# A change to a kernel

A Trainium2 kernel in raw Bass. Each change is traced through the code before it is run; then its result is given, and at the end why.

## The inputs

From the reference program:

~~~python
D_MODEL = 1024
BATCH = 1
SEQ = 1024
DEPTH = 1
SB_HEADS = 8
SB_HEAD_DIM = D_MODEL // SB_HEADS
SB_WIDTH = SB_HEADS * SB_HEAD_DIM
SB_BLOCK = 128
HG_HEADS = 8
HG_KEY_DIM = 128
HG_VAL_DIM = D_MODEL // HG_HEADS
HG_KEY_WIDTH = HG_HEADS * HG_KEY_DIM
HG_VAL_WIDTH = HG_HEADS * HG_VAL_DIM
HG_CHUNK = 64
N_BRANCHES = 2
RMS_EPS = 1e-6
IN_WIDTHS = (SB_WIDTH, SB_WIDTH, SB_WIDTH, SB_WIDTH,
             HG_KEY_WIDTH, HG_KEY_WIDTH, HG_VAL_WIDTH, HG_VAL_WIDTH,
             N_BRANCHES * D_MODEL)
IN_WIDTH = sum(IN_WIDTHS)
kernel_name = "hybrid_stickbreak_hgrn2_gated"
_drawn_inputs = setup_inputs
def setup_inputs(seed: int = 0) -> dict:
    key = jax.random.key(seed)
    ks = jax.random.split(key, 11)
    f32 = jnp.float32
    x = jax.random.normal(ks[0], (BATCH, SEQ, D_MODEL), f32)
    norm_g = 1.0 + 0.02 * jax.random.normal(ks[1], (DEPTH, D_MODEL), f32)
    w_in = jax.random.normal(ks[2], (DEPTH, D_MODEL, IN_WIDTH), f32) * D_MODEL ** -0.5
    b_gate = 0.1 * jax.random.normal(ks[3], (DEPTH, N_BRANCHES * D_MODEL), f32)
    lb_logits = 0.5 * jax.random.normal(ks[4], (DEPTH + 1, HG_HEADS, HG_KEY_DIM), f32)
    hg_norm_g = 1.0 + 0.02 * jax.random.normal(ks[5], (DEPTH, HG_HEADS, HG_VAL_DIM), f32)
    w_sb_proj = jax.random.normal(ks[6], (DEPTH, SB_WIDTH, D_MODEL), f32) * SB_WIDTH ** -0.5
    w_hg_proj = jax.random.normal(ks[7], (DEPTH, HG_VAL_WIDTH, D_MODEL), f32) * HG_VAL_WIDTH ** -0.5
    w_out = jax.random.normal(ks[8], (DEPTH, D_MODEL, D_MODEL), f32) * D_MODEL ** -0.5
    final_norm_g = 1.0 + 0.02 * jax.random.normal(ks[9], (D_MODEL,), f32)
    return {"x": x, "norm_g": norm_g, "w_in": w_in, "b_gate": b_gate, "lb_logits": lb_logits,
            "hg_norm_g": hg_norm_g, "w_sb_proj": w_sb_proj, "w_hg_proj": w_hg_proj,
            "w_out": w_out, "final_norm_g": final_norm_g}
def setup_inputs(seed=0):
    import zlib
    import numpy as np
    out = dict(_drawn_inputs(seed))
    spreads = {}
    factors = {'norm_g': 4.786,
     'b_gate': 4.224,
     'lb_logits': 3.246,
     'hg_norm_g': 8.0,
     'final_norm_g': 2.849}
    for name, (base, spread) in spreads.items():
        noise = np.random.default_rng([zlib.crc32(name.encode()), seed]).standard_normal(out[name].shape)
        drawn = base * np.exp(spread * noise) if base else spread * noise
        out[name] = __import__('jax').numpy.asarray(drawn.astype(out[name].dtype))
    for name, factor in factors.items():
        out[name] = (out[name] * factor).astype(out[name].dtype)
    return out
~~~

## The kernel

This version passes the check below. Parts that the changes do not touch are left out, as marked.

~~~python
from contextlib import ExitStack
import concourse.bass as bass
from concourse import mybir
F32 = mybir.dt.float32
F32R = mybir.dt.float32r
I32 = mybir.dt.int32
ACT = mybir.ActivationFunctionType
ALU = mybir.AluOpType
P = 128
D = 1024
S = 1024
KT = D // P
NT = S // P
HEADS = 8
HALF = S // 2
QUAD = KT // 2
# ... lines 17 to 23 left out
IDENT_MADE = 2
EARLIER_MADE = 8
CONSTANTS = EARLIER_MADE + 2 * MASKED
# ... lines 27 to 37 stand in the diff
QK_PAIR, VZ_PAIR, QF_PAIR, IZ_PAIR, GATE_PAIR = range(5)
N_HEAD_PAIRS = HEADS * len(HEAD_PAIRS)
N_GATE_PANELS = 2 * D // P
# ... lines 41 to 43 left out
PAIR_POINTS = 2 * PRODUCTS
# ... lines 45 to 58 left out
OUT_COLUMNS = (2, 3, 0, 1, 4, 5, 6, 7)
# ... lines 60 to 71 left out
def need(engine, semaphore, value):
    if isinstance(value, int) and value <= 0:
        return
# ... lines 75 to 81 stand in the diff
    with ctx:
        def sem(name):
            return ctx.enter_context(nc.semaphore(name))
        KB = 1024
        BLOCK = 4 * KB
        BASE = (nc.sbuf_base + 31) // 32 * 32
        def place(name, offset, free, dt=F32):
            return nc.alloc_sbuf_tensor_at(name, [P] + list(free), dt, offset=BASE + offset)
# ... lines 90 to 100 stand in the diff
        b_hi = place("b_hi", W + 8 * KB, [PRODUCTS, QUAD, P], F32R)
        b_lo = place("b_lo", W + 22 * KB, [PRODUCTS, QUAD, P], F32R)
        b_sum = place("b_sum", W + 22 * KB, [PRODUCTS, QUAD, P])
# ... lines 104 to 107 left out
        def block_at(i):
            return REST + i * BLOCK + (32 if i > 12 else 0) + (32 if i > 14 else 0)
        u2 = place("u2", block_at(0), [HALF])
        u3 = place("u3", block_at(0) + 2 * KB, [HALF])
        z_out = place("z_out", block_at(1), [S])
        v_tok = place("v_tok", block_at(2), [NT, P])
        k_hi = place("k_hi", block_at(3), [S], F32R)
        k_lo = place("k_lo", block_at(4), [S], F32R)
        k_raw = place("k_raw", block_at(4), [S])
        q_hi = place("q_hi", block_at(5), [S], F32R)
        q_lo = place("q_lo", block_at(6), [S], F32R)
        q_raw = place("q_raw", block_at(6), [S])
# ... lines 120 to 136 left out
        turn_in = place("turn_in", block_at(15), [S])
        scT = place("scT", block_at(16), [S])
        qk_lo = place("qk_lo", block_at(16), [S], F32R)
        at = block_at(17)
        ident = place("ident", at, [P])
# ... lines 142 to 160 stand in the diff
            return block_at(5 + 2 * e + part) if e < 6 else (2 * (e - 6) + part) * BLOCK
        def tiles(name, of, dt=F32):
# ... lines 163 to 188 left out
        banks = ctx.enter_context(nc.psum_tensor("banks", [P, 8, HALF], F32))
        pj = [banks[:, 0, :], banks[:, 1, :]]
        hb = banks[:, 4:6, :].rearrange("p a n -> p (a n)")
        turned = banks[:, 6, :]
# ... lines 193 to 199 stand in the diff
        rms_x = sem("rms_x")
        rstd_ready = sem("rstd_ready")
        xn_ready = sem("xn_ready")
# ... lines 203 to 211 stand in the diff
        w_loaded = sem("w_loaded")
        other_loaded = sem("other_loaded")
        raw_sum = sem("raw_sum")
        hi_ready = sem("hi_ready")
        w_ready = sem("w_ready")
        product_done = sem("product_done")
        block_taken = sem("block_taken")
        first_taken = sem("first_taken")
        p1_copied = sem("p1_copied")
        c12_step = sem("c12_step")
        k_hi_ready = sem("k_hi_ready")
        q_hi_ready = sem("q_hi_ready")
        qk_split = sem("qk_split")
# ... lines 225 to 297 left out
        def halfs(t, b):
            return t[:, b * HALF:(b + 1) * HALF]
        def quarter(t, i):
            return t[:, i * S // 4:(i + 1) * S // 4]
        def flat(t):
            return t[:, :, :].rearrange("p k n -> p (k n)")
        def part_of(b, s):
            return b[:, s, :, :].rearrange("p k e -> p (k e)")
# ... lines 306 to 312 stand in the diff
            return osb_in[e], 32
        def ohg_loads(e):
# ... lines 315 to 320 stand in the diff
        def out_bank(g):
            return banks[:, (g + 2) % 8, :]
# ... lines 323 to 325 left out
            return wo_hi[:, column - 4, :, :], wo_lo[:, column - 4, :, :]
        @block.sync
# ... lines 328 to 339 stand in the diff
                load_pair(4 * h + pair, [group * D + h * P for group in HEAD_PAIRS[pair]])
            def load_gate_pair(g):
                if g == 1:
                    sp.wait_ge(qk_done, 8 * HEADS)
# ... lines 344 to 347 left out
                raw, loaded, _ = gate_raw(g)
# ... lines 349 to 369 left out
            def store_gate(g, i):
                sp.wait_ge(gate_made[i], g + 1)
                sp.dma_start(gate_d[2 * g + i], gate_out[i][:, :]).then_inc(gate_stored[i], 16)
            def load_panel(t, source, first):
                if isinstance(t, int) and t < 2:
                    sp.wait_ge(raw_sum, 4 * (N_PAIRS - 1))
                else:
# ... lines 377 to 394 stand in the diff
            with sp.Fori(0, HEADS - 2) as i:
                step(i + 1, True)
                load_head_pair(i + 2, 0)
# ... lines 398 to 440 left out
        def _(pool):
# ... lines 442 to 475 left out
            pool.wait_ge(const_made, made)
            def tt(dst, a, b, op):
                return nc.gpsimd.tensor_tensor(dst, a, b, op)
            def split(n, order, s, raw):
                place_in = order.index(s) + 1
# ... lines 481 to 487 stand in the diff
                pool.wait_ge(raw_sum, 4 * n + RAW_T5)
                tt(t2[:, :, :].rearrange("p k e -> p (k e)"), raw_block(1, 1, raw), part_of(b_sum, P5), ALU.subtract).then_inc(raw_sum, 1)
            def sum_t4(n, raw=w_raw):
                pool.wait_ge(raw_sum, 4 * n + RAW_T6)
                tt(part_of(b_sum, P4), raw_block(1, 0, raw), t2[:, :, :].rearrange("p k e -> p (k e)"), ALU.subtract).then_inc(raw_sum, 1)
# ... lines 493 to 515 stand in the diff
                sum_t7(n, raw)
                split(n, SPLIT_ORDER, P7, part_of(b_sum, P7))
                freed(n, P5)
# ... lines 519 to 524 left out
                split(n, SPLIT_ORDER, P2, raw_block(1, 0, raw))
                freed(n, P3)
                split(n, SPLIT_ORDER, P3, raw_block(1, 1, raw))
# ... lines 528 to 536 stand in the diff
                pool.wait_ge(panel_hi, t + 1)
                nc.gpsimd.tensor_tensor(lo, w_raw[:, t % 2, :, :], hi.bitcast(F32), ALU.subtract).then_inc(panel_ready, 1)
            for t in range(HG_PANEL0 + KT - 1):
                if t < 2:
                    pool.wait_ge(product_done, PRODUCTS * (N_PAIRS - 1) + (P7 if t == 0 else P2) + 1)
                split_panel(t, w_hi[:, t % 2, :, :], w_lo[:, t % 2, :, :])
            for e in range(KT):
                if e == 2:
                    split_panel(LAST_HG_PANEL, w_hi[:, 1, :, :], w_lo[:, 1, :, :])
                hi, lo = out_weights(OUT_COLUMNS[e])
                split_panel(out_panel(e), hi, lo)
        @block.scalar
        def _(act):
            def copy(dst, src):
                return nc.scalar.activation(dst, src, ACT.Copy)
            act.wait_ge(const_made, IDENT_MADE)
            nc.scalar.activation(square_dump[:, 0:P], ident[:, :], ACT.Sqrt).then_inc(ss_done, 1)
            def norm_tiles(first, n):
                for i in range(first, first + n):
                    act.wait_ge(x_in[i], 16)
                    act.wait_ge(ss_done, i + 1)
                    nc.scalar.activation(square_dump[:, :], x_tok[:, i, :], ACT.Square,
                                         accum_out=rstd[:, i:i + 1]).then_inc(ss_done, 1)
                    act.wait_ge(ss_done, i + 2)
                    nc.scalar.activation(rstd[:, i:i + 1], rstd[:, i:i + 1], ACT.Sqrt, scale=1.0 / D, bias=EPS).then_inc(rms_x, 1)
            def raw_operand(s, raw=w_raw):
                return {P1: raw_block(0, 0, raw), P2: raw_block(1, 0, raw), P3: raw_block(1, 1, raw), P4: part_of(b_sum, P4),
# ... lines 564 to 607 stand in the diff
                act.wait_ge(product_done, PRODUCTS * n + 1)
                act.wait_ge(block_taken, 5 * n - 2)
                copy(u3[:, :], pair_bank(pair, P1)).then_inc(p1_copied, 1)
            def pair_point(pair, n, p, next_raw=(), last=False):
                if p == 1:
                    split(n, P4)
                    copy_p1(pair, n)
                following = {6: P1, 7: P7, 9: P6, 10: P5, 11: P2, 12: P3}
                if p in following and not last:
                    split(n + 1, following[p], *next_raw)
# ... lines 618 to 671 left out
            def high_part(h, i):
                hi, raw, made = ((qk_hi, scT, 1), (pair_hi, pair_raw, 2), (quad_hi, quad_raw, 4))[i]
# ... lines 674 to 676 left out
                nc.scalar.activation(hi[:, :], raw[:, :], ACT.Copy, scale=float(P)).then_inc(part_hi, 1)
            def first_half(h, attend):
                a = h - 1
# ... lines 680 to 688 stand in the diff
                    if u == PAIR_POINTS + 9:
                        act.wait_ge(product_done, PRODUCTS * n + P2 + 1)
                        need(act, tok_done, 4 * h)
# ... lines 692 to 701 left out
            def second_half(h):
                for u in range(POINTS):
# ... lines 704 to 731 left out
                    if u == 15:
                        act.wait_ge(block_taken, 5 * (4 * h + 2) + 5)
                        act.wait_ge(first_taken, 4 * h + 3)
                        need(act, hg_norm, h)
                        nc.scalar.activation(scT[:, :], hq[:, :], ACT.Sigmoid).then_inc(hq_sig, 1)
                    if u in FINISH_AT:
# ... lines 738 to 746 stand in the diff
                second_half(i + 1)
            def make_gate(g, i, cols, src):
                return nc.scalar.activation(gate_out[i][:, cols], src, ACT.Sigmoid, bias=bg[:, 2 * g + i:2 * g + i + 1])
            def finish_gate(g):
                act.wait_ge(block_taken, 5 * (N_HEAD_PAIRS + g) + 5)
# ... lines 752 to 857 left out
            for i in range(NT):
# ... lines 859 to 862 left out
                nc.scalar.activation(rstd[:, i:i + 1], rstd[:, i:i + 1], ACT.Sqrt, scale=1.0 / D, bias=left_ss[:, i:i + 1]).then_inc(res_rms, 1)
        @block.vector
        def _(dve):
# ... lines 866 to 873 stand in the diff
                    v.tensor_scalar(x_tok[:, i, :], x_tok[:, i, :], rstd[:, i:i + 1], None, ALU.mult).then_inc(xn_ready, 1)
            def low_part(s, k, g, made):
# ... lines 876 to 905 stand in the diff
            def take(n, taken, products, dst, bank, other):
                dve.wait_ge(product_done, PRODUCTS * n + products)
                if taken:
                    dve.wait_ge(block_taken, 5 * n + taken)
                tt(dst, bank, other, ALU.add).then_inc(block_taken, 1)
            def take_u2(pair, n):
                dve.wait_ge(p1_copied, n + 1)
                take(n, 0, P6 + 1, u2[:, :], pair_bank(pair, P6), u3[:, :])
            def take_u3(pair, n):
                take(n, 1, P7 + 1, u3[:, :], pair_bank(pair, P7), u2[:, :])
            def take_c22(pair, n, h=None):
                second = {QK_PAIR: k_raw, VZ_PAIR: z_out, QF_PAIR: forget, IZ_PAIR: z_out}
                if pair < GATE_PAIR:
                    dst = second[pair]
                else:
                    dst = gate_out[1]
                if pair == VZ_PAIR:
                    need(dve, z_stored, 32 * h)
                if pair == IZ_PAIR:
                    dve.wait_ge(z_stored, 32 * h + 16)
                take(n, 2, P5 + 1, halfs(dst, 1), pair_bank(pair if pair < GATE_PAIR else n, P5), u3[:, :])
            def take_c12(pair, n):
                dst = (k_raw, z_out, forget, z_out, gate_out[1])[pair]
                take(n, 3, P3 + 1, halfs(dst, 0), pair_bank(pair if pair < GATE_PAIR else n, P3), u2[:, :])
# ... lines 930 to 940 left out
            def k_low(h):
                dve.wait_ge(k_hi_ready, h + 1)
                tt(k_lo[:, :], k_raw[:, :], k_hi[:, :].bitcast(F32), ALU.subtract).then_inc(qk_split, 1)
            def q_low(h):
                dve.wait_ge(q_hi_ready, h + 1)
                tt(q_lo[:, :], q_raw[:, :], q_hi[:, :].bitcast(F32), ALU.subtract).then_inc(qk_split, 1)
# ... lines 947 to 1105 left out
            def second_half(h, attended_before):
# ... lines 1107 to 1128 left out
                take_c22(IZ_PAIR, n + 1, h)
                prepare_quads(h)
                low_products(h, 1)
# ... lines 1132 to 1160 stand in the diff
                first_half(i + 1, 4 * i + 4, (QK_PAIR, VZ_PAIR), True)
                second_half(i + 1, True)
            dve.wait_ge(pv_done, 8 * HEADS)
            dve.wait_ge(z_stored, 32 * HEADS)
# ... lines 1165 to 1278 left out
        def _(pe):
            mm = nc.tensor.matmul
            pe.wait_ge(const_made, IDENT_MADE)
# ... lines 1282 to 1291 stand in the diff
                return last
            def product_waits(n, s):
                if s == P1:
                    pe.wait_ge(w_ready, PRODUCTS * n + 1)
# ... lines 1296 to 1312 left out
            def project(parity, n, p):
                s = p // 2
                if p % 2 == 0:
                    product_waits(n, s)
                last = multiply(pair_bank(parity, s), s, range(2 * (p % 2), 2 * (p % 2) + 2), s <= P5)
                if p % 2 == 1:
                    last.then_inc(product_done, 1)
            def tile(t, n):
                return t[:, n * P:(n + 1) * P]
            def turn_tokens():
                for bank, first in ((attended, 0), (turned, 4)):
                    for i in range(4):
                        last = nc.tensor.transpose(tile(bank, i), tile(turn_in, first + i), ident[:, :])
                    last.then_inc(tok_done, 1)
# ... lines 1327 to 1332 stand in the diff
                bank, n_banks, m = score_banks(j)
                for c in range(n_banks):
                    for z, (q, k) in enumerate(((q_hi, k_hi), (q_hi, k_lo), (q_lo, k_hi))):
                        last = mm(banks[:, bank + c, 0:m], tile(q, j), k[:, c * m:(c + 1) * m], start=z == 0, stop=z == 2)
# ... lines 1337 to 1436 left out
            def first_half(h):
                for u in range(POINTS):
                    pair = u // PAIR_POINTS
                    project(pair, 4 * h + pair, u % PAIR_POINTS)
                    hg_pieces(h - 1, u)
            def second_half(h):
                for u in range(POINTS):
# ... lines 1444 to 1450 left out
                        attend_sb(h, PV_AT[u])
                    if u in TURN_AT and not turned_first(*TURN_AT[u]):
# ... lines 1453 to 1487 stand in the diff
                second_half(i + 1)
            for g in range(N_GATE_PAIRS):
                for p in range(PAIR_POINTS):
# ... lines 1491 to 1552 left out
~~~

## The check

Each version is built for the chip and then run in the instruction-level simulator with its race detector on. The run must end, and the outputs must be finite and agree with the reference within bounds. A version can fail by a data race, a semaphore race, a deadlock, NaN or inf, wrong values, a read of memory that it has not written, or a refusal by the build. The simulator fills memory that was never written with NaN and refuses most reads of bytes that still belong to an earlier tile.

## Change 1, to the kernel above

~~~diff
--- before.py
+++ after.py
@@ -27,11 +27,12 @@
 SB_Q, SB_K, SB_V, SB_Z, HG_Q, HG_F, HG_I, HG_Z, GATES = range(9)
 P1, P6, P7, P5, P2, P3, P4 = range(7)
 PRODUCTS = 7
-FIRST_ORDER = (P1, P2, P4, P5, P7, P6, P3)
+SECOND_ORDER = (P1, P2, P4, P7, P6, P5, P3)
 PAIR_BANKS = ((0, 1, 2, 3), (1, 0, 3, 2))
-FIRST_BANKS = {P1: 0, P2: 1, P4: 4, P5: 3, P7: 2, P6: 5, P3: 6}
+SECOND_BANKS = {P1: 4, P2: 5, P4: 6, P7: 7, P6: 2, P5: 4, P3: 3}
 SPLIT_ORDER = (P1, P7, P6, P5, P2, P3, P4)
-FIRST_SPLIT_ORDER = (P1, P2, P4, P5, P7, P6, P3)
+FIRST_BLOCKS = ((0, 0), (1, 0), (0, 1), (1, 1))
+SECOND_SPLIT_ORDER = (P1, P2, P4, P5, P3, P7, P6)
 SPLITS_BEFORE = {s: max(SPLIT_ORDER.index(t) for t in range(s + 1)) + 1 for s in range(PRODUCTS)}
 RAW_T7, RAW_T5, RAW_T6, RAW_T4 = range(1, 5)
 HEAD_PAIRS = ((SB_Q, SB_K), (SB_V, SB_Z), (HG_Q, HG_F), (HG_I, HG_Z))
@@ -75,7 +76,9 @@
     engine.wait_ge(semaphore, value)
 def products_before(n, s):
     if isinstance(n, int) and n == 0:
-        return FIRST_ORDER.index(s) + 1
+        return PRODUCTS
+    if isinstance(n, int) and n == 1:
+        return PRODUCTS + SECOND_ORDER.index(s) + 1
     return PRODUCTS * n + s + 1
 def build(nc, x, norm_g, w_in, b_gate, lb_logits, hg_norm_g, w_sb, w_hg, w_out, final_g, out):
     ctx = ExitStack()
@@ -90,11 +93,13 @@
         OPERAND = 16 * KB
         a_hi = [place(f"a_hi{s}", s * OPERAND, [QUAD, HALF], F32R) for s in range(PRODUCTS)]
         a_lo = [place(f"a_lo{s}", s * OPERAND + 8 * KB, [QUAD, HALF], F32R) for s in range(PRODUCTS)]
+        raw_a11 = place("raw_a11", P7 * OPERAND, [QUAD, HALF])
+        raw_s3 = place("raw_s3", P7 * OPERAND + 8 * KB, [QUAD, HALF])
+        raw_a21 = place("raw_a21", P5 * OPERAND, [QUAD, HALF])
         raw_s1 = place("raw_s1", P5 * OPERAND + 8 * KB, [QUAD, HALF])
-        raw_a11 = place("raw_a11", P7 * OPERAND + 8 * KB, [QUAD, HALF])
-        raw_a22 = place("raw_a22", P6 * OPERAND + 8 * KB, [QUAD, HALF])
-        raw_a12 = place("raw_a12", P3 * OPERAND + 8 * KB, [QUAD, HALF])
-        raw_a21 = place("raw_a21", P3 * OPERAND, [QUAD, HALF])
+        raw_s2 = place("raw_s2", P6 * OPERAND + 8 * KB, [QUAD, HALF])
+        a21_hi = place("a21_hi", P3 * OPERAND, [QUAD, HALF], F32R)
+        a21_lo = place("a21_lo", P3 * OPERAND + 8 * KB, [QUAD, HALF], F32R)
         W = PRODUCTS * OPERAND
         w_raw = place("w_raw", W, [2, KT, P])
         w_other = place("w_other", W + 38 * KB + 3 * BLOCK, [2, KT, P])
@@ -142,19 +147,23 @@
         mean_w = place("mean_w", at + 512, [P], F32R)
         level_mask = place("level_mask", at + 1024, [MASKED, P // 2])
         at += 1024 + MASKED * 256
-        ng = place("ng", at, [KT])
-        lb = place("lb", at + 32, [HEADS])
-        one_m_lb = place("one_m_lb", at + 64, [HEADS])
-        hgn = place("hgn", at + 96, [HEADS])
-        bg = place("bg", at + 128, [N_GATE_PANELS])
+        small = place("small", at, [6 * KT])
+        ng, lb_low, lb_high, hgn, bg = (small[:, i * KT:(i + n) * KT] for i, n in ((0, 1), (1, 1), (2, 1), (3, 1), (4, 2)))
         chunk_total = place("chunk_total", at + 192, [NT])
         left_ss = place("left_ss", at + 192, [NT])
         rstd = place("rstd", at + 224, [NT])
-        lb_in = place("lb_in", at + 256, [2, HEADS])
+        lb = place("lb", at + 256, [HEADS])
+        one_m_lb = place("one_m_lb", at + 288, [HEADS])
         earlier = place("earlier", at + 320, [P], F32R)
         ident_r = place("ident_r", at + 832, [P], F32R)
         x_tok = place("x_tok", block_at(3), [NT, D])
         earlier_raw = place("earlier_raw", block_at(11), [P])
+        small_rows = place("small_rows", block_at(11) + 512, [P])
+        first_b = {rows_panel: [place(f"first_b{i}_{part}", block_at(at_block) + j * 2 * KB, [QUAD, P], F32R) for j, part in enumerate(("hi", "lo"))]
+                   for i, (rows_panel, at_block) in enumerate((((0, 0), 0), ((1, 0), 15), ((1, 1), 12)))}
+        raw_a12 = place("raw_a12", block_at(13), [QUAD, HALF])
+        raw_s4 = raw_a12
+        first_out = place("first_out", block_at(1), [4, HALF])
         square_dump = place("square_dump", block_at(16), [D])
         gate_out = [place("gate_out0", block_at(1), [S]), place("gate_out1", block_at(2), [S])]
         def own_tile(e, part):
@@ -193,7 +202,11 @@
         attended = banks[:, 7, :]
         x_in = [sem(f"x_in{i}") for i in range(NT)]
         small_in = sem("small_in")
-        ng_in = sem("ng_in")
+        small_turned = sem("small_turned")
+        small_ready = sem("small_ready")
+        first_panel = [sem("first_panel0"), sem("first_panel1")]
+        first_copied = sem("first_copied")
+        first_rows_done = sem("first_rows_done")
         const_made = sem("const_made")
         rounded = sem("rounded")
         ss_done = sem("ss_done")
@@ -203,9 +216,14 @@
         xT_done = sem("xT_done")
         a_hi_ready = sem("a_hi_ready")
         a_ready = sem("a_ready")
+        a2_hi_ready = sem("a2_hi_ready")
+        a2_ready = sem("a2_ready")
         a_raw_ready = sem("a_raw_ready")
         a_back = sem("a_back")
-        a_sum = sem("a_sum")
+        s3_made = sem("s3_made")
+        s2_made = sem("s2_made")
+        s1_made = sem("s1_made")
+        s4_made = sem("s4_made")
         s_hi_ready = sem("s_hi_ready")
         s_ready = sem("s_ready")
         lb_step = sem("lb_step")
@@ -306,7 +324,7 @@
         def raw_block(rows, panel, raw=w_raw):
             return raw[:, panel, rows * QUAD:(rows + 1) * QUAD, :].rearrange("p k e -> p (k e)")
         def gate_raw(g):
-            return (w_raw, w_loaded, 32 * (N_HEAD_PAIRS + 1 + g // 2)) if g % 2 == 0 else (w_other, other_loaded, 32 * (g // 2 + 1))
+            return (w_raw, w_loaded, 32 * (N_HEAD_PAIRS + g // 2)) if g % 2 == 0 else (w_other, other_loaded, 32 * (g // 2 + 1))
         def by_rows(w):
             return w.rearrange("(k p) e -> p k e", p=P)
         def osb_loads(e):
@@ -315,6 +333,8 @@
             return ohg_in[e % 2], 32 * (e // 2 + 1)
         def xT_bank(g):
             return banks[:, g if g < KT else 2 + (g - KT) % 6, :]
+        def first_weights(rows, panel):
+            return (b_hi[:, P6, :, :], b_lo[:, P6, :, :]) if (rows, panel) == (0, 1) else first_b[rows, panel]
         def pair_bank(n, s):
             r1, r6, r7, r5 = PAIR_BANKS[n % 2]
             return banks[:, {P1: r1, P6: r6, P7: r7, P5: r5, P2: r1, P3: r5, P4: r7}[s], :]
@@ -328,12 +348,16 @@
         def _(sp):
             def load_x(i):
                 sp.dma_start(x_tok[:, i, :], x[0, i * P:(i + 1) * P, :]).then_inc(x_in[i], 16)
-            def load_small(dst, src):
-                sp.dma_start(dst, src).then_inc(small_in, 16)
+            def load_small(row, n, src):
+                sp.dma_start(small_rows[row:row + n, :], src).then_inc(small_in, 16)
             def load_pair(n, columns):
                 if isinstance(n, int) and n == 1:
                     sp.wait_ge(w_ready, PRODUCTS)
-                need(sp, raw_sum, 4 * n)
+                elif isinstance(n, int) and n == 2:
+                    sp.wait_ge(raw_sum, 4 * n)
+                    sp.wait_ge(w_ready, PRODUCTS + SECOND_SPLIT_ORDER.index(P3) + 1)
+                else:
+                    sp.wait_ge(raw_sum, 4 * n)
                 for i in range(2):
                     sp.dma_start(w_raw[:, i, :, :], by_rows(w_in[0])[:, :, bass.ds(columns[i], P)]).then_inc(w_loaded, 16)
             def load_head_pair(h, pair):
@@ -377,18 +401,18 @@
                     sp.wait_ge(panel_ready, t - 1)
                 sp.dma_start(w_raw[:, t % 2, :, :],
                              by_rows(source)[:, :, bass.ds(first, P)]).then_inc(panel_loaded[t % 2], 16)
-            for i in range(NT // 2):
+            load_x(0)
+            load_small(0, KT, norm_g[0].rearrange("(k p) -> k p", p=P))
+            load_small(KT, KT, lb_logits[0])
+            load_small(2 * KT, KT, lb_logits[1])
+            load_small(3 * KT, KT, hg_norm_g[0])
+            load_small(4 * KT, 2 * KT, b_gate[0].rearrange("(k p) -> k p", p=P))
+            for i in range(1, NT // 2):
                 load_x(i)
-            with nc.allow_non_contiguous_dma(reason="gains and biases, one value to a partition"):
-                sp.dma_start(ng[:, :], norm_g[0].rearrange("(k p) -> p k", p=P)).then_inc(ng_in, 16)
-            load_head_pair(0, 0)
+            for i in range(2):
+                sp.dma_start(w_raw[:, i, :, :], by_rows(w_in[0])[:, :, HEAD_PAIRS[0][i] * D:HEAD_PAIRS[0][i] * D + P]).then_inc(first_panel[i], 16)
             for i in range(NT // 2, NT):
                 load_x(i)
-            with nc.allow_non_contiguous_dma(reason="gains and biases, one value to a partition"):
-                load_small(lb_in[:, 0, :], lb_logits[0].rearrange("h p -> p h"))
-                load_small(lb_in[:, 1, :], lb_logits[1].rearrange("h p -> p h"))
-                load_small(hgn[:, :], hg_norm_g[0].rearrange("h p -> p h"))
-                load_small(bg[:, :], b_gate[0].rearrange("(k p) -> p k", p=P))
             step(0, False)
             load_head_pair(1, 0)
             store_z(0, 3, hz_d)
@@ -481,7 +505,7 @@
                 pool.wait_ge(hi_ready, PRODUCTS * n + place_in)
                 tt(part_of(b_lo, s), raw, part_of(b_hi, s).bitcast(F32), ALU.subtract).then_inc(w_ready, 1)
             def sum_t7(n, raw=w_raw):
-                tt(part_of(b_sum, P7), raw_block(1, 1, raw), raw_block(0, 1, raw), ALU.subtract).then_inc(raw_sum, 1)
+                tt(part_of(b_sum, P7), raw_block(0, 1, raw), raw_block(1, 1, raw), ALU.subtract).then_inc(raw_sum, 1)
             def sum_t5(n, raw=w_raw):
                 tt(part_of(b_sum, P5), raw_block(0, 1, raw), raw_block(0, 0, raw), ALU.subtract).then_inc(raw_sum, 1)
             def sum_t6(n, raw=w_raw):
@@ -493,23 +517,33 @@
             def freed(n, s):
                 pool.wait_ge(product_done, products_before(n - 1, s))
             t2_flat = t2[:, :, :].rearrange("p k e -> p (k e)")
-            pool.wait_ge(w_loaded, 32)
-            split(0, FIRST_SPLIT_ORDER, P1, raw_block(0, 0))
-            split(0, FIRST_SPLIT_ORDER, P2, raw_block(1, 0))
-            sum_t7(0)
-            sum_t5(0)
-            sum_t6(0)
-            sum_t4(0)
-            split(0, FIRST_SPLIT_ORDER, P4, part_of(b_sum, P4))
-            split(0, FIRST_SPLIT_ORDER, P5, part_of(b_sum, P5))
+            for i, (rows, panel) in enumerate(FIRST_BLOCKS):
+                pool.wait_ge(hi_ready, i + 1)
+                hi, lo = first_weights(rows, panel)
+                tt(lo.rearrange("p k e -> p (k e)"), raw_block(rows, panel), hi.rearrange("p k e -> p (k e)").bitcast(F32),
+                   ALU.subtract).then_inc(w_ready, 1 if i < 3 else 4)
             for i, (dst, s) in enumerate(((raw_a11, P1), (raw_a12, P2))):
                 pool.wait_ge(a_ready, QUAD * (i + 1))
                 tt(flat(dst), flat(a_hi[s]).bitcast(F32), flat(a_lo[s]).bitcast(F32), ALU.add).then_inc(a_back, 1)
-            split(0, FIRST_SPLIT_ORDER, P7, part_of(b_sum, P7))
-            split(0, FIRST_SPLIT_ORDER, P6, t2_flat)
-            split(0, FIRST_SPLIT_ORDER, P3, raw_block(1, 1))
+            def second_split(s, raw):
+                split(1, SECOND_SPLIT_ORDER, s, raw)
+            pool.wait_ge(w_loaded, 32)
+            second_split(P1, raw_block(0, 0))
+            second_split(P2, raw_block(1, 0))
+            tt(part_of(b_sum, P5), raw_block(0, 1), raw_block(0, 0), ALU.subtract).then_inc(raw_sum, 5)
+            pool.wait_ge(raw_sum, 5)
+            tt(t2_flat, raw_block(1, 1), part_of(b_sum, P5), ALU.subtract).then_inc(raw_sum, 1)
+            pool.wait_ge(raw_sum, 6)
+            tt(part_of(b_sum, P4), raw_block(1, 0), t2_flat, ALU.subtract).then_inc(raw_sum, 1)
+            second_split(P4, part_of(b_sum, P4))
+            second_split(P5, part_of(b_sum, P5))
+            second_split(P3, raw_block(1, 1))
+            tt(part_of(b_sum, P7), raw_block(0, 1), raw_block(1, 1), ALU.subtract).then_inc(raw_sum, 1)
+            second_split(P7, part_of(b_sum, P7))
+            pool.wait_ge(first_rows_done, 1)
+            second_split(P6, t2_flat)
             def prepare(n, raw=w_raw, loaded=w_loaded, count=None):
-                pool.wait_ge(loaded, 32 * n + 32 if count is None else count)
+                pool.wait_ge(loaded, 32 * n if count is None else count)
                 freed(n, P1)
                 split(n, SPLIT_ORDER, P1, raw_block(0, 0, raw))
                 freed(n, P7)
@@ -528,9 +562,9 @@
                 freed(n, P4)
                 sum_t4(n, raw)
                 split(n, SPLIT_ORDER, P4, part_of(b_sum, P4))
-            prepare(1)
-            with pool.Fori(0, N_HEAD_PAIRS - 2) as i:
-                prepare(i + 2)
+            prepare(2)
+            with pool.Fori(0, N_HEAD_PAIRS - 3) as i:
+                prepare(i + 3)
             for g in range(N_GATE_PAIRS):
                 prepare(N_HEAD_PAIRS + g, *gate_raw(g))
             def split_panel(t, hi, lo):
@@ -564,44 +598,90 @@
                         P5: part_of(b_sum, P5), P6: t2[:, :, :].rearrange("p k e -> p (k e)"), P7: part_of(b_sum, P7)}[s]
             def made_by(s):
                 return {P4: RAW_T4, P5: RAW_T5, P6: RAW_T6, P7: RAW_T7}.get(s, 0)
-            def split_first(s):
-                act.wait_ge(w_loaded, 32)
-                need(act, raw_sum, made_by(s))
+            def split_first(i):
+                rows, panel = FIRST_BLOCKS[i]
+                act.wait_ge(first_panel[panel], 16)
+                copy(first_weights(rows, panel)[0].rearrange("p k e -> p (k e)"), raw_block(rows, panel)).then_inc(hi_ready, 1 if i < 3 else 4)
+            def split_second(s):
+                if s in (P1, P2, P3):
+                    act.wait_ge(w_loaded, 32)
+                else:
+                    act.wait_ge(raw_sum, {P5: 5, P6: 6, P4: 7, P7: 8}[s])
+                if s == P6:
+                    act.wait_ge(first_rows_done, 1)
                 copy(part_of(b_hi, s), raw_operand(s)).then_inc(hi_ready, 1)
             def split(n, s, raw=w_raw, loaded=w_loaded, count=None):
                 if made_by(s):
                     act.wait_ge(raw_sum, 4 * n + made_by(s))
                 else:
-                    act.wait_ge(loaded, 32 * n + 32 if count is None else count)
+                    act.wait_ge(loaded, 32 * n if count is None else count)
                 act.wait_ge(product_done, products_before(n - 1, s))
                 copy(part_of(b_hi, s), raw_operand(s, raw)).then_inc(hi_ready, 1)
+            def first_high(k):
+                act.wait_ge(xT_done, k + 1)
+                nc.scalar.activation(a_hi[P1 if k < QUAD else P2][:, k % QUAD, :], xT_bank(k), ACT.Copy,
+                                     scale=ng[:, k:k + 1]).then_inc(a_hi_ready, 1)
+            def second_high(k):
+                act.wait_ge(xT_done, KT + k + 1)
+                hi = a21_hi if k < QUAD else a_hi[P4]
+                nc.scalar.activation(hi[:, k % QUAD, :], xT_bank(KT + k), ACT.Copy, scale=ng[:, k:k + 1]).then_inc(a2_hi_ready, 1)
+            def take_first(i, done):
+                act.wait_ge(product_done, done)
+                copy(first_out[:, i, :], banks[:, i % 2 if i in (0, 3) else 1 - i % 2, :]).then_inc(first_copied, 1)
+            def sum_high(s, raw, made):
+                act.wait_ge(made, QUAD if s != P3 else 1)
+                if s == P3:
+                    act.wait_ge(product_done, PRODUCTS)
+                copy(flat(a_hi[s]), flat(raw)).then_inc(s_hi_ready, 1)
             norm_tiles(0, 4)
+            split_first(0)
+            split_first(1)
+            act.wait_ge(small_ready, 1)
+            for k in range(4):
+                first_high(k)
+            split_first(2)
+            split_first(3)
+            norm_tiles(4, 1)
+            first_high(4)
+            first_high(5)
+            norm_tiles(5, 1)
+            first_high(6)
+            first_high(7)
+            norm_tiles(6, 2)
             act.wait_ge(const_made, EARLIER_MADE)
             copy(earlier[:, :], earlier_raw[:, :]).then_inc(rounded, 1)
             copy(ident_r[:, :], ident[:, :]).then_inc(rounded, 1)
-            split_first(P1)
-            split_first(P2)
-            act.wait_ge(ng_in, 16)
-            for k in range(KT):
-                act.wait_ge(xT_done, k + 1)
-                nc.scalar.activation(a_hi[P1 if k < QUAD else P2][:, k % QUAD, :], xT_bank(k), ACT.Copy,
-                                     scale=ng[:, k:k + 1]).then_inc(a_hi_ready, 1)
-            norm_tiles(4, 4)
-            for s in FIRST_SPLIT_ORDER[2:]:
-                split_first(s)
+            split_second(P1)
+            split_second(P2)
+            take_first(0, 1)
+            for k in range(QUAD):
+                act.wait_ge(xT_done, KT + k + 1)
+                nc.scalar.activation(raw_a21[:, k, :], xT_bank(KT + k), ACT.Copy, scale=ng[:, k:k + 1]).then_inc(a_raw_ready, 1)
+                second_high(k)
+                if k == 2:
+                    take_first(2, 2)
+            split_second(P4)
+            split_second(P5)
+            split_second(P3)
+            for k in range(QUAD, KT):
+                second_high(k)
+            sum_high(P7, raw_s3, s3_made)
+            split_second(P7)
+            split_second(P6)
+            sum_high(P6, raw_s2, s2_made)
+            sum_high(P5, raw_s1, s1_made)
+            take_first(1, 3)
+            take_first(3, PRODUCTS)
+            act.wait_ge(product_done, products_before(1, P1))
+            copy(u3[:, :], banks[:, SECOND_BANKS[P1], :]).then_inc(p1_copied, 2)
+            sum_high(P3, raw_s4, s4_made)
+            act.wait_ge(xT_done, 2 * KT)
+            copy(k_hi[:, :], first_out[:, 2:4, :].rearrange("p a n -> p (a n)")).then_inc(k_hi_ready, 1)
+            copy(q_hi[:, :], first_out[:, 0:2, :].rearrange("p a n -> p (a n)")).then_inc(q_hi_ready, 1)
             act.wait_ge(lb_step, 1)
-            nc.scalar.activation(lb[:, :], lb_in[:, 0, :], ACT.Sigmoid).then_inc(lb_step, 1)
-            for k in range(KT):
-                g = KT + k
-                act.wait_ge(xT_done, g + 1)
-                raw = raw_a21 if k < QUAD else raw_a22
-                nc.scalar.activation(raw[:, k % QUAD, :], xT_bank(g), ACT.Copy, scale=ng[:, k:k + 1]).then_inc(a_raw_ready, 1)
-                if k >= QUAD:
-                    nc.scalar.activation(a_hi[P4][:, k % QUAD, :], xT_bank(g), ACT.Copy,
-                                         scale=ng[:, k:k + 1]).then_inc(a_hi_ready, 1)
-            for s, raw, sums in ((P5, raw_s1, 1), (P7, raw_a11, 2), (P6, raw_a22, 3), (P3, raw_a12, 4)):
-                act.wait_ge(a_sum, sums if s != P3 else 4)
-                copy(flat(a_hi[s]), flat(raw)).then_inc(s_hi_ready, 1)
+            nc.scalar.activation(lb[:, :], lb_low, ACT.Sigmoid).then_inc(lb_step, 1)
+            for t in SPLIT_ORDER[:-1]:
+                split(2, t)
             def take_c11(n, dst):
                 copy(halfs(dst, 0), pair_bank(n, P1)).then_inc(first_taken, 1)
             def copy_p1(pair, n):
@@ -680,9 +760,8 @@
                 for u in range(POINTS):
                     pair, p = u // PAIR_POINTS, u % PAIR_POINTS
                     n = 4 * h + pair
-                    if not (isinstance(h, int) and h == 0 and pair == 0 and p == 1):
-                        pair_point(pair, n, p)
-                    if u == 9 and (not isinstance(h, int) or h > 0):
+                    pair_point(pair, n, p)
+                    if u == 9:
                         act.wait_ge(product_done, PRODUCTS * n + P2 + 1)
                         need(act, sb_stored, 16 * h)
                         take_c11(pair, q_raw)
@@ -738,9 +817,6 @@
                         finish_sb(h, FINISH_AT[u])
                     if u in HIGH_AT:
                         high_part(h, HIGH_AT[u])
-            act.wait_ge(product_done, 1)
-            copy(u3[:, :], banks[:, FIRST_BANKS[P1], :]).then_inc(p1_copied, 1)
-            first_half(0, False)
             second_half(0)
             with act.Fori(0, HEADS - 1) as i:
                 first_half(i + 1, True)
@@ -866,8 +942,8 @@
             v = nc.vector
             def tt(dst, a, b, op):
                 return v.tensor_tensor(dst, a, b, op)
-            def scale_x(first):
-                for i in range(first, first + 4):
+            def scale_x(first, n):
+                for i in range(first, first + n):
                     dve.wait_ge(rms_x, i + 1)
                     v.reciprocal(rstd[:, i:i + 1], rstd[:, i:i + 1]).then_inc(rstd_ready, 1)
                     dve.wait_ge(rstd_ready, i + 1)
@@ -876,30 +952,56 @@
                 dve.wait_ge(a_hi_ready, made)
                 v.scalar_tensor_tensor(out=a_lo[s][:, k % QUAD, :], in0=xT_bank(g), scalar=ng[:, k:k + 1],
                                        in1=a_hi[s][:, k % QUAD, :].bitcast(F32), op0=ALU.mult, op1=ALU.subtract).then_inc(a_ready, 1)
-            scale_x(0)
-            for k in range(KT):
-                low_part(P1 if k < QUAD else P2, k, k, k + 1)
-            dve.wait_ge(small_in, 16 * 4)
-            tt(lb_in[:, 0, :], lb_in[:, 0, :], lb_in[:, 1, :], ALU.subtract).then_inc(lb_step, 1)
-            scale_x(4)
-            for k in range(QUAD, KT):
-                low_part(P4, k, KT + k, KT + k - QUAD + 1)
+            def second_low(k):
+                dve.wait_ge(a2_hi_ready, k + 1)
+                hi, lo = (a21_hi, a21_lo) if k < QUAD else (a_hi[P4], a_lo[P4])
+                v.scalar_tensor_tensor(out=lo[:, k % QUAD, :], in0=xT_bank(KT + k), scalar=ng[:, k:k + 1],
+                                       in1=hi[:, k % QUAD, :].bitcast(F32), op0=ALU.mult, op1=ALU.subtract).then_inc(a2_ready, 1)
+            def from_bank(dst, k, other, op):
+                return v.scalar_tensor_tensor(out=dst[:, k % QUAD, :], in0=xT_bank(KT + k), scalar=ng[:, k:k + 1],
+                                              in1=other[:, k % QUAD, :], op0=ALU.mult, op1=op)
+            def make_s3(k):
+                dve.wait_ge(a_back, 1)
+                from_bank(raw_s3, k, raw_a11, ALU.subtract).then_inc(s3_made, 1)
             def low_sum(s, raw, made):
                 dve.wait_ge(s_hi_ready, made)
                 tt(flat(a_lo[s]), flat(raw), flat(a_hi[s]).bitcast(F32), ALU.subtract).then_inc(s_ready, 1)
-            dve.wait_ge(a_raw_ready, KT)
-            tt(flat(raw_s1), flat(raw_a21), flat(raw_a22), ALU.add).then_inc(a_sum, 1)
-            dve.wait_ge(a_back, 1)
-            tt(flat(raw_a11), flat(raw_a11), flat(raw_a21), ALU.subtract).then_inc(a_sum, 1)
-            low_sum(P5, raw_s1, 1)
-            dve.wait_ge(a_sum, 2)
-            tt(flat(raw_a22), flat(raw_a22), flat(raw_a11), ALU.subtract).then_inc(a_sum, 1)
-            dve.wait_ge(a_sum, 3)
+            dve.wait_ge(small_turned, 1)
+            v.tensor_copy(small[:, :], xT_bank(KT - 1)[:, 0:6 * KT]).then_inc(small_ready, 1)
+            scale_x(0, 4)
+            for k in range(KT):
+                low_part(P1 if k < QUAD else P2, k, k, k + 1)
+                if k in (3, 5):
+                    scale_x(4 + (k - 3) // 2, 1)
+            scale_x(6, 2)
+            dve.wait_ge(small_ready, 1)
+            tt(lb_low, lb_low, lb_high, ALU.subtract).then_inc(lb_step, 1)
+            second_low(0)
+            make_s3(0)
+            second_low(1)
+            make_s3(1)
+            for k in range(2, QUAD):
+                second_low(k)
+            second_low(QUAD)
+            second_low(QUAD + 1)
+            make_s3(2)
+            make_s3(3)
+            second_low(QUAD + 2)
+            second_low(QUAD + 3)
+            for k in range(QUAD, KT):
+                dve.wait_ge(s3_made, k - QUAD + 1)
+                from_bank(raw_s2, k, raw_s3, ALU.add).then_inc(s2_made, 1)
+            for k in range(QUAD, KT):
+                dve.wait_ge(a_raw_ready, k - QUAD + 1)
+                from_bank(raw_s1, k, raw_a21, ALU.add).then_inc(s1_made, 1)
+            dve.wait_ge(s2_made, QUAD)
+            low_sum(P7, raw_s3, 1)
             dve.wait_ge(a_back, 2)
-            tt(flat(raw_a12), flat(raw_a12), flat(raw_a22), ALU.subtract).then_inc(a_sum, 1)
-            low_sum(P7, raw_a11, 2)
-            low_sum(P6, raw_a22, 3)
-            low_sum(P3, raw_a12, 4)
+            tt(flat(raw_s4), flat(raw_a12), flat(raw_s2), ALU.subtract).then_inc(s4_made, 1)
+            dve.wait_ge(s4_made, 1)
+            low_sum(P6, raw_s2, 2)
+            low_sum(P5, raw_s1, 3)
+            low_sum(P3, raw_s4, 4)
             dve.wait_ge(lb_step, 2)
             v.tensor_scalar(one_m_lb[:, :], lb[:, :], -1.0, 1.0, ALU.mult, ALU.add).then_inc(lb_step, 1)
             dve.wait_ge(lb_step, 3)
@@ -1132,29 +1234,30 @@
                 low_products(h, 2)
                 take_c12(IZ_PAIR, n + 1)
                 take_c21(IZ_PAIR, n + 1, h)
-            def first_bank(s):
-                return banks[:, FIRST_BANKS[s], :]
-            dve.wait_ge(p1_copied, 1)
-            dve.wait_ge(product_done, 2)
-            tt(halfs(q_raw, 0), first_bank(P2), u3[:, :], ALU.add).then_inc(first_taken, 1)
-            dve.wait_ge(product_done, FIRST_ORDER.index(P6) + 1)
-            tt(u2[:, :], first_bank(P6), u3[:, :], ALU.add).then_inc(block_taken, 1)
-            dve.wait_ge(block_taken, 1)
-            tt(u3[:, :], first_bank(P7), u2[:, :], ALU.add).then_inc(block_taken, 1)
-            dve.wait_ge(block_taken, 2)
-            tt(halfs(k_raw, 1), first_bank(P5), u3[:, :], ALU.add).then_inc(block_taken, 1)
-            tt(u2[:, :], first_bank(P5), u2[:, :], ALU.add).then_inc(c12_step, 1)
+            def second_bank(s):
+                return banks[:, SECOND_BANKS[s], :]
+            def second_done(s):
+                dve.wait_ge(product_done, products_before(1, s))
+            dve.wait_ge(p1_copied, 2)
+            second_done(P2)
+            tt(halfs(turn_in, 0), second_bank(P2), u3[:, :], ALU.add).then_inc(first_taken, 2)
+            dve.wait_ge(k_hi_ready, 1)
+            tt(k_lo[:, :], first_out[:, 2:4, :].rearrange("p a n -> p (a n)"), k_hi[:, :].bitcast(F32), ALU.subtract).then_inc(qk_split, 1)
+            dve.wait_ge(q_hi_ready, 1)
+            tt(q_lo[:, :], first_out[:, 0:2, :].rearrange("p a n -> p (a n)"), q_hi[:, :].bitcast(F32), ALU.subtract).then_inc(qk_split, 1)
+            second_done(P6)
+            tt(u2[:, :], second_bank(P6), u3[:, :], ALU.add).then_inc(block_taken, 6)
+            dve.wait_ge(block_taken, 6)
+            tt(u3[:, :], second_bank(P7), u2[:, :], ALU.add).then_inc(block_taken, 1)
+            dve.wait_ge(block_taken, 7)
+            second_done(P5)
+            dve.wait_ge(qk_split, 2)
+            tt(halfs(z_out, 1), second_bank(P5), u3[:, :], ALU.add).then_inc(block_taken, 1)
+            tt(u2[:, :], second_bank(P5), u2[:, :], ALU.add).then_inc(c12_step, 1)
             dve.wait_ge(c12_step, 1)
-            dve.wait_ge(product_done, PRODUCTS)
-            tt(halfs(k_raw, 0), first_bank(P3), u2[:, :], ALU.add).then_inc(block_taken, 1)
-            tt(halfs(q_raw, 1), first_bank(P4), u3[:, :], ALU.add).then_inc(block_taken, 1)
-            k_low(0)
-            q_low(0)
-            take_u2(VZ_PAIR, 1)
-            take_u3(VZ_PAIR, 1)
-            take_c22(VZ_PAIR, 1, 0)
-            take_c12(VZ_PAIR, 1)
-            take_c21(VZ_PAIR, 1, 0)
+            second_done(P3)
+            tt(halfs(z_out, 0), second_bank(P3), u2[:, :], ALU.add).then_inc(block_taken, 1)
+            tt(halfs(turn_in, 1), second_bank(P4), u3[:, :], ALU.add).then_inc(block_taken, 1)
             dve.wait_ge(const_made, CONSTANTS)
             second_half(0, False)
             with dve.Fori(0, HEADS - 1) as i:
@@ -1282,10 +1385,8 @@
             def turn_x(tile, k):
                 return nc.tensor.transpose(xT_bank(KT * (tile // 4) + k)[:, tile % 4 * P:(tile % 4 + 1) * P],
                                            x_tok[:, tile, k * P:(k + 1) * P], ident[:, :])
-            def multiply(bank, s, ks, opens, h_ready=None):
+            def multiply(bank, s, ks, opens):
                 for k in ks:
-                    if h_ready is not None:
-                        pe.wait_ge(a_ready, h_ready + k + 1)
                     for z, (w, t) in enumerate(((b_hi, a_hi), (b_hi, a_lo), (b_lo, a_hi))):
                         last = mm(bank, w[:, s, k, :], t[s][:, k, :], start=opens and k == 0 and z == 0,
                                   stop=k == QUAD - 1 and z == 2, skip_group_check=not opens)
@@ -1327,6 +1428,8 @@
             def scores(h, j):
                 if j == 0:
                     pe.wait_ge(qk_split, 2 * h + 2)
+                    if isinstance(h, int) and h == 0:
+                        pe.wait_ge(c12_step, 1)
                     need(pe, on_done, 2 * h)
                 elif j > 1:
                     pe.wait_ge(sig_done, 8 * h + (j - 1 if j < 4 else j))
@@ -1453,35 +1556,78 @@
                         turn(h, *TURN_AT[u])
                     if u in QK_AT:
                         scores(h, QK_AT[u])
+            pe.wait_ge(small_in, 16 * 5)
+            nc.tensor.transpose(xT_bank(KT - 1)[:, 0:6 * KT], small_rows[0:6 * KT, :], ident[0:6 * KT, 0:6 * KT]).then_inc(small_turned, 1)
             for i in range(4):
                 pe.wait_ge(xn_ready, i + 1)
                 for k in range(KT):
+                    if i == 0 and k == KT - 1:
+                        pe.wait_ge(small_ready, 1)
                     last = turn_x(i, k)
                     if i == 3:
                         last.then_inc(xT_done, 1)
-            def first_product(s):
-                pe.wait_ge(w_ready, FIRST_SPLIT_ORDER.index(s) + 1)
-                if s in (P5, P7, P6, P3):
-                    pe.wait_ge(s_ready, {P5: 1, P7: 2, P6: 3, P3: 4}[s])
-                multiply(banks[:, FIRST_BANKS[s], :], s, range(QUAD), True,
-                         {P1: 0, P2: QUAD, P4: KT}.get(s)).then_inc(product_done, 1)
-            pe.wait_ge(a_ready, QUAD)
-            first_product(P1)
-            first_product(P2)
-            pe.wait_ge(xn_ready, NT)
-            for k in range(KT):
-                need(pe, a_raw_ready, k - 5)
+            def first_block(rows, panel, k, closes=True):
+                tokens, bank = rows, banks[:, panel, :]
+                hi, lo = first_weights(k // QUAD, panel)
+                if tokens == 0:
+                    h_hi, h_lo = a_hi[P1 if k < QUAD else P2], a_lo[P1 if k < QUAD else P2]
+                else:
+                    h_hi, h_lo = (a21_hi, a21_lo) if k < QUAD else (a_hi[P4], a_lo[P4])
+                for z, (w, t) in enumerate(((hi, h_hi), (hi, h_lo), (lo, h_hi))):
+                    last = mm(bank, w[:, k % QUAD, :], t[:, k % QUAD, :], start=k == 0 and z == 0, stop=k == KT - 1 and z == 2,
+                              skip_group_check=True)
+                return last
+            def turn_second(k):
                 for i in range(4, NT):
                     last = turn_x(i, k)
                 last.then_inc(xT_done, 1)
-            for s in FIRST_ORDER[2:]:
-                first_product(s)
+            for k in range(KT):
+                pe.wait_ge(a_ready, k + 1)
+                if k % QUAD == 0:
+                    pe.wait_ge(w_ready, k // QUAD + 1)
+                last = first_block(0, 0, k)
+            last.then_inc(product_done, 1)
+            for k in range(KT):
+                if k % QUAD == 0:
+                    pe.wait_ge(w_ready, (3, 7)[k // QUAD])
+                if k == QUAD:
+                    pe.wait_ge(xn_ready, NT)
+                    for t in range(6):
+                        turn_second(t)
+                last = first_block(0, 1, k)
+            last.then_inc(product_done, 1)
+            for k in range(KT):
+                pe.wait_ge(a2_ready, k + 1)
+                if k == 0:
+                    pe.wait_ge(first_copied, 1)
+                last = first_block(1, 0, k)
+                if k == KT - 1:
+                    last.then_inc(product_done, 1)
+                if k == 0:
+                    pe.wait_ge(first_copied, 2)
+                last = first_block(1, 1, k)
+                if k == QUAD - 1:
+                    last.then_inc(first_rows_done, 1)
+                if k in (1, 2):
+                    pe.wait_ge(s3_made, k)
+                    pe.wait_ge(a_raw_ready, k)
+                    turn_second(5 + k)
+            last.then_inc(product_done, 4)
+            def second_product(s):
+                pe.wait_ge(w_ready, PRODUCTS + SECOND_SPLIT_ORDER.index(s) + 1)
+                if s in (P7, P6, P5, P3):
+                    pe.wait_ge(s_ready, {P7: 1, P6: 2, P5: 3, P3: 4}[s])
+                if s == P1:
+                    pe.wait_ge(s3_made, QUAD)
+                if s == P4:
+                    pe.wait_ge(s1_made, QUAD)
+                if s == P5:
+                    pe.wait_ge(p1_copied, 2)
+                multiply(banks[:, SECOND_BANKS[s], :], s, range(QUAD), True).then_inc(product_done, 1)
+            for s in SECOND_ORDER:
+                second_product(s)
             pe.wait_ge(const_made, CONSTANTS)
             pe.wait_ge(rounded, 2)
-            pe.wait_ge(first_taken, 1)
-            pe.wait_ge(block_taken, 1)
-            for p in range(PAIR_POINTS):
-                project(1, 1, p)
             second_half(0)
             with pe.Fori(0, HEADS - 1) as i:
                 first_half(i + 1)
~~~

### Trace

1. The diff, in order.
 - Orders and banks: `FIRST_*` tables go; `SECOND_ORDER`, `SECOND_BANKS`, `SECOND_SPLIT_ORDER` and `FIRST_BLOCKS` arrive.
 - `products_before`: pair 0 returns 7, pair 1 returns 7 plus its order.
 - SBUF: new raw sums, `a21_hi/lo` in the P3 slot, `small`, `small_rows`, `first_b`, `raw_a12`, `first_out`.
 - Semaphores: `small_turned`, `small_ready`, `first_panel`, `first_copied`, `first_rows_done`, `a2_*`, `s1_made` to `s4_made`.
 - SP: loads by row; pair 0 counts on `first_panel`; the `w_loaded` base falls by 32.
 - Pool: first splits, pair 1 splits, `prepare(2)`, loop `N_HEAD_PAIRS - 3`.
 - ACT: new prologue. `first_half(0)` is removed.
 - DVE: new sums and pair 1 takes.
 - PE: pair 0 by plain blocks, pair 1 by seven products in `SECOND_BANKS`.

2. Counts over pair 0. `hi_ready` and `w_ready`: 1+1+1+4 = 7. `product_done`: 1, 2, then 3 (`k == KT - 1`, rows 1 panel 0), then `inc(product_done, 4)` = 7. `raw_sum` starts with 5, so 5, 6, 7, 8 = 4·2. `p1_copied` +2; `first_taken` +2; `block_taken` 6+1+1+1+1 = 10 = 5·2. `qk_split` 2, `k_hi_ready` 1, `q_hi_ready` 1. All match the totals two pairs leave.

3. Algebra of pair 1. `sum_t7` becomes B12 − B22, and S3 = A11 − A21 by `make_s3`: `scalar_tensor_tensor` gives bank·ng − raw_a11 = A21 − A11. So both signs flip: (A21−A11)(B12−B22) = (A11−A21)(B22−B12). S2 = A22 + raw_s3 = A22 + A21 − A11, as S1 − A11; correct. S4 = A12 − S2; S1 = A22 + A21. T5 = B12 − B11, T6 = B22 − T5, T4 = B21 − T6. The old order had S2 = A22 − (A11 − A21), the same value. The signs hold for `prepare` too, since P7's operand keeps the flipped sign.

4. The `small` transpose. Five loads of 16 fill rows 0–7, 8–15, 16–23, 24–31 and 32–47: 48 rows. `pe.wait_ge(small_in, 16 * 5)` waits for them all, so sharing one semaphore is safe. Columns after the turn: ng 0–7, lb_low 8–15, lb_high 16–23, hgn 24–31, bg 32–47. `small` is 192 bytes, ending at `at + 192`, where `chunk_total` starts. `ident` was made before `IDENT_MADE`. PE then waits `small_ready` before `turn_x(0, 7)` writes bank 7. Tiles 0's banks 0–6 are other banks.

5. `one_m_lb` at +288 ends at +320, where `earlier` begins; `lb` ends at +288. No overlap.

6. Does `small_rows` overlap x? `x_tok` covers blocks 3 to 10 (32 KiB of 4 KiB blocks), and block 11 holds `earlier_raw` in 512 bytes, then `small_rows` in 512. Clear. `first_b` at blocks 0, 15, 12, `raw_a12` at 13–14, `first_out` at 1–2. A `[QUAD, HALF]` tile is 4·512·4 = 8 KiB, and `block_at(14)` carries the same 32-byte offset as 13 (`i > 12`), so it ends at block 15's start or before. Block 16 is `square_dump`.

7. ACT's panel 0 split: `split_first(0)` waits `first_panel[0]`, and `first_weights(0,0)` is block 0, which `u2` shares. `u2` is first written by DVE after `second_done(P6)`, when product_done has passed 7 plus five. PE read `first_b` earlier. Block 15 is `turn_in`, written by DVE after P2 of pair 1, so also after. `b_hi[P6]` holds block (0,1) until `first_rows_done`, set at k = 3 of rows 1 panel 1, the last reader of rows 0; both splits of P6 wait it.

8. `w_raw` reuse. SP loads pair 1 after `w_ready` 7. Pool's fourth subtract raises it to 7, following in its queue the earlier ones; ACT's copies precede through `hi_ready`. Does Pool's last completion cover the first three subtracts? Each increment lands on completion, and 7 needs all four. For pair 2, SP waits `raw_sum` 8 and `w_ready` 7 + 4 + 1 = 12 (P3 index 4). raw reads by P1, P2, P3 and T5, T6, T4, T7 are then done.

9. Pool's second splits write `b_lo`, and `b_sum` sits at the same W + 22 KiB. `b_lo[P1]` overlays `b_sum[P1]` alone, index by index. Pair 0's `b_lo[P6]` is slot 1, freed by `first_rows_done`; the T5 sum goes to slot P5 = 3. T7 goes to slot 2. No collision. `t2` is read by `split_second(P6)` after `raw_sum` 6.

10. The `a_*` slots. `raw_a11` is P7's hi slot and `raw_s3` P7's lo slot. ACT's `sum_high(P7)` writes `a_hi[P7]`, over `raw_a11`, after `s3_made` 4: the readers are done. `low_sum(P7)` writes `a_lo[P7]` in place over `raw_s3`, after `s2_made` 4. `raw_s2` is P6's lo slot, and S4 reads it before `low_sum(P6)` on DVE. Is that ordered? `s4_made` 1 is waited first. ACT's `sum_high(P6)` reads `raw_s2`; `low_sum` waits `s_hi_ready` 2. `raw_a21` is P5's hi slot, and `sum_high(P5)` waits `s1_made` 4, after all readers. `a21_*` in P3: `sum_high(P3)` waits product_done 7, and `low_sum(P3)` waits `s_hi_ready` 4.

11. PSUM for x. `xT_bank(8+k)` is 2 + k%6: banks 2–7 for k 0–5, then 2, 3 for k 6, 7. First-half transposes used 0–7. Block (0,0) goes to bank 0 after `a_ready` 1: bank 0 is read. Bank 1 in block (0,1) follows `a_ready` 8. `turn_second` comes in bank 2–7 after all `a_ready` 8. Turn 6 rewrites bank 2 (k 0): its readers are `raw_a21` (`a_raw_ready` 1), `second_high(0)`, `second_low(0)` and `make_s3(0)`. PE, at k = 1, waits `a2_ready` 2, `s3_made` 1, `a_raw_ready` 1; `a2_ready` covers `second_high`. Turn 7 at k = 2 rewrites bank 3 alike with 2.

12. Pair 1 banks: P1→4, which held k 2 and `xT_bank(8+2)`. Readers of k 2: raw, high, low, `make_s3(2)`; P1 waits `s3_made` 4, and the block loop passed `a2_ready` 8. Does the raw copy precede? `second_high(2)` follows `raw_a21` 2 in ACT's queue, and is complete. P2→5 is k 3: same. P4→6 (k 4): `s1_made` 4, after `s2_made`? s2 and s1 both read banks; `from_bank` s1 instructions follow s2's on DVE, in order. P7→7 (k 5): the same wait came earlier at P4. P6→2 (k 6), P3→3 (k 7): after. P5→4 waits `p1_copied` 2; DVE's P2 sum uses `u3`, not bank 4.

13. Deadlock over ACT order. ACT runs `take_first(0, 1)`, then k 0–2 with `take_first(2, 2)` at k = 2. `product_done` 2 needs block (0,1) complete, with `w_ready` 7: Pool gets `hi_ready` 7 early. PE then runs six turns before k = 4 of (0,1); ok. The turns need xn 8: DVE `scale_x(6,2)` after `norm_tiles(6,2)`, before any second reads. `make_s3(0)` waits `a_back` 1: Pool, after four subtracts, waits `a_ready` 4. Fine. Then `split_second(P4)` waits `raw_sum` 7, which needs pair 1's load; Pool's P1 and P2 need ACT's, issued earlier. `split_second(P3)` precedes `second_high(4..7)`; Pool P5 and P3 need no PE. `split_second(P7)` needs raw_sum 8 after Pool's P3; fine. P6 waits `first_rows_done`: PE k = 3, needing turns 6 and 7 at k 1, 2, so `s3_made` 2 and `a2_ready` 4: present.
 `take_first` mapping: i = 0 bank 0, i = 2 bank 1, i = 1 bank 0, i = 3 bank 1. `first_copied` 1 and 2 clear banks 0 and 1 for rows 1, k = 0.

14. `sum_high(P3)` waits `s4_made`: DVE made it after `low_sum(P7)` and `a_back` 2. But ACT reaches it after the copy into `u3`, needing P1 of pair 1, which needs `w_ready` 8 and `s3_made`: satisfied. PE's P3 then needs `s_ready` 4. DVE `low_sum(P3)` waits `s_hi_ready` 4, no cycle. `copy(k_hi)` writes block 3, inside `x_tok`, after `xT_done` 16. Last turns done: yes. `q_hi` in 5. `k_lo`, block 4, follows through `k_hi_ready`.

15. `z_out` is block 1 and `first_out` blocks 1–2. DVE's `z_out` write waits `qk_split` 2 (DVE readers), and ACT's reads precede those. In PE `scores` j = 0 waits `c12_step` 1, since score banks may be those `u2` reads in P5; `qk_split` no longer implies it. Do score banks or `second_half(0)`'s project(0, 2) need the pair 1 takes? `product_waits` is left out; the tail `first_taken`/`block_taken` waits were removed. Pair 2 writes banks 0, 1, 2, 3: P1 into 0, P6 into 1, P7 into 2, P5 into 3. Banks 0 and 1 were read through `take_first(1, 3)` and `take_first(3, 7)`, which precede the copy into `u3` and hence P5's `p1_copied` 2. Bank 2 (P6, first take, block_taken 6) and bank 3 (P3, take at 9) depend on unseen generic waits, which for P7 and P5 would await the previous pair's takes; pair 1 in the ordinary banks uses 2 and 3 for its own P5, P7, P3 and P4, so such waits are needed anyway.

16. DVE's banks 6 and 4: P4 in bank 6 is read last; `turned` and `attended` use 6 and 7. `turn_tokens` reads `turn_in`, written by that same take, so it must wait for it. `hb` is 4–5; bank 5 read by `first_taken`.

17. ACT ends with `split(2, t)` for `SPLIT_ORDER[:-1]`, six splits; P4 comes at `pair_point` p = 1, as usual. `split(2, P1)` waits `w_loaded` 64 = pairs 1 and 2; `products_before(1, s)`. ACT waits there for pair 1's P3 for `split(2, P3)` with 14: PE has all its inputs. DVE's `lb_step` 2 wait precedes those takes, and ACT issued the sigmoid earlier. `gate_raw` base 32·(N + g/2): pairs 1..31 give 31, gate 0 the 32nd; consistent.

18. The riskiest new access is bank 2 and 3 reuse by turns 6 and 7 and by pair 2; the first is closed by `pe.wait_ge(s3_made, k)`, the second rests on the left-out waits. Legality: fp32 reads of PSUM by `scalar_tensor_tensor` have one PSUM input each. The printed lines show no certain fault, so a pass is forecast, with a residual race risk.

Verdict before the run: it passes the check (chance of passing: 70 in 100).

### Result

The version failed with a data race.

~~~text
RaceCondition: Single-core race (core 0)
READ(first_out_131) without proper synchronization with prior op WRITE(first_out_131) which is Activation instruction #57, but this READ is only synchronized with Activation instructions through #51.
Prior Instruction I-1089 : ACT Activation wait:S[product_done]>=7 out=[dt.float32@first_out_131_set+1536:[[2048, 128], [1, 512]]] in=[dt.float32@banks_set+512:[[4096, 128], [1, 512]], 0, 1, 0] func=ActivationFunctionType.Copy  update:S[first_copied]++1
Current Instruction I-1096 : ACT Activation wait:S[xT_done]>=16 out=[dt.float32r@k_hi_82_set:[[1024, 128], [1, 1024]]] in=[dt.float32@first_out_131_set+1024:[[2048, 128], [1, 1024]], 0, 1, 0] func=ActivationFunctionType.Copy  update:S[k_hi_ready]++1
~~~

## Trying a fix

The message sets I-1089, ACT's `take_first(3, PRODUCTS)`, which writes `first_out` slice 3 (+1536), against I-1096, ACT's `k_hi` copy, which reads slices 2 and 3 (+1024). Both sit in one queue, but the read waits only `xT_done` 16, which PE raised earlier; #57 is not covered, only ACT through #51. Change 1 added both lines. `take_first` raises `first_copied` in the order 0, 2, 1, 3, so 4 covers all slices. A wait for 4 before the `k_hi` copy also serves the `q_hi` copy, and DVE's reads through `k_hi_ready` and `q_hi_ready`. Printed lines show a similar gap: `copy_p1` for pair 2 rewrites `u3` after `block_taken` 8, while DVE's pair 1 take that reaches 10 still reads `u3`. Left-out waits likely cover it; a prologue wait for 10 closes it regardless.

~~~diff
--- before.py
+++ after.py
@@ -677,4 +677,5 @@
             sum_high(P3, raw_s4, s4_made)
             act.wait_ge(xT_done, 2 * KT)
+            act.wait_ge(first_copied, 4)
             copy(k_hi[:, :], first_out[:, 2:4, :].rearrange("p a n -> p (a n)")).then_inc(k_hi_ready, 1)
             copy(q_hi[:, :], first_out[:, 0:2, :].rearrange("p a n -> p (a n)")).then_inc(q_hi_ready, 1)
@@ -683,4 +684,5 @@
             for t in SPLIT_ORDER[:-1]:
                 split(2, t)
+            act.wait_ge(block_taken, 10)
             def take_c11(n, dst):
                 copy(halfs(dst, 0), pair_bank(n, P1)).then_inc(first_taken, 1)
~~~

All four increments of `first_copied` precede the new wait in ACT's queue, so it cannot deadlock and orders every slice before its reads. DVE reaches `block_taken` 10 from inputs that ACT, Pool and PE have already issued, before `second_half(0)` needs anything, so that wait should end too. No memory or count changes. The residual risk is a hidden race at pair 2, over banks 2 and 3, where the deciding waits are not printed. Chance of passing: 72 in 100.

The patched version passed the check.

The passing run confirms the wait for `first_copied` 4; the patched version was not run on a chip. That wait cures the reported race. The wait for `block_taken` 10 was not tested alone. Whether it is needed rests on left-out waits, and the try's "likely cover it" is a guess about them. It gives up the overlap of ACT's start on `second_half(0)` with DVE's last pair 1 takes. The printed lines show no other place to mend.

## Why change 1 failed

The deciding rule: as the message shows, issue order on ACT does not order a read after a write by ACT itself; a wait or an explicit drain must. Before the change `k_raw` and `q_raw` of head 0 were filled by DVE, in the removed prologue lines, so no copy by ACT itself was the source of these splits.

Chip harm is unclear. The Trainium skill on VectorE reports stale same-engine reads between consecutive ops with no semaphore and says one intervening DVE op removes them. Here two ACT copies, the one into `u3` and `sum_high(P3)`, stand between the pair.

The trace in hindsight. Step 14 went wrong. For the `k_hi` copy it checked only that the destination, inside `x_tok`, was free, not who wrote the source. Step 15 wrote "ACT's reads precede those" and ordered only the later overwriting of `first_out`. The increment `first_copied` had waiters only in PE, for values 1 and 2, while four copies are made; values 3 and 4 had no waiter, which showed the gap.

Step 12's "follows `raw_a21` 2 in ACT's queue, and is complete" is a different and sound argument: the completion of the later `second_high(2)` is observed through `a2_hi_ready` and `a2_ready`, and it covers earlier ACT work. The patched version leaves that place unchanged. Step 18's "The printed lines show no certain fault" was false, since both copies and every wait between them are printed.

No step asked when `u3` may be overwritten: `copy_p1` for pair 2 waits `block_taken` 5·2−2 = 8, but the P4 sum reads `u3` after the increment to 8. Whether left-out waits already closed this cannot be seen from the printed lines, and the run does not settle it, because both waits were added together.

To carry over. When a change makes an engine read a new buffer that the same engine filled, find the semaphore that each write increments and check that, before the read, the engine has waited for a count that covers every write it reads, or for the completion of a later compute instruction of that engine, itself or through another engine that had waited for it, or has made an explicit drain. A completion semaphore whose last values nobody awaits is a sign to look closer, not a proof of a fault.
